# A change to a kernel

A Trainium2 kernel in Tile for eight cores. Each change is traced through the code before it is run; then its result is given, and at the end why.

## The inputs

From the reference program:

~~~python
D_MODEL = 1024
BATCH = 1
SEQ = 512
DEPTH = 1
PLE_DIM = 256
GLA_HEADS = 4
GLA_DK = D_MODEL // 8
GLA_DV = D_MODEL // 4
GLA_GATE_RANK = 16
GLA_GATE_TAU = 16.0
GLA_CHUNK = 64
MOBA_HEADS = 8
MOBA_DH = D_MODEL // 8
MOBA_BLOCK = 256
MOBA_TOPK = 3
MOBA_QCHUNK = 32
D_FF = 4 * D_MODEL
EPS = 1e-6
IN_SPLITS = (
    GLA_HEADS * GLA_DK,
    GLA_HEADS * GLA_DK,
    GLA_HEADS * GLA_DV,
    GLA_GATE_RANK,
    GLA_HEADS * GLA_DV,
    MOBA_HEADS * MOBA_DH,
    MOBA_HEADS * MOBA_DH,
    MOBA_HEADS * MOBA_DH,
    D_MODEL,
    D_MODEL,
)
N_IN = sum(IN_SPLITS)
kernel_name = 'hybrid_gla_moba_gated_block'
_drawn_inputs = setup_float32
def setup_float32(seed: int = 0) -> dict:
    key = jax.random.key(0)
    ks = jax.random.split(key, 20)
    def nrm(k, shape, fan_in, scale=1.0):
        return jax.random.normal(k, shape, jnp.float32) * (scale * fan_in ** -0.5)
    def gain(k, shape):
        return 1.0 + 0.05 * jax.random.normal(k, shape, jnp.float32)
    return {
        'x': jax.random.normal(ks[0], (BATCH, SEQ, D_MODEL), jnp.float32),
        'p': jax.random.normal(ks[1], (DEPTH, BATCH, SEQ, PLE_DIM), jnp.float32),
        'norm_mix': gain(ks[2], (DEPTH, D_MODEL)),
        'w_in': nrm(ks[3], (DEPTH, D_MODEL, N_IN), D_MODEL),
        'gla_gate_w2': nrm(ks[4], (DEPTH, GLA_GATE_RANK, GLA_HEADS * GLA_DK), GLA_GATE_RANK),
        'gla_gate_b': 0.1 * jax.random.normal(ks[5], (DEPTH, GLA_HEADS * GLA_DK), jnp.float32),
        'gla_out_norm': gain(ks[6], (DEPTH, GLA_HEADS, GLA_DV)),
        'moba_q_norm': gain(ks[7], (DEPTH, MOBA_DH)),
        'moba_k_norm': gain(ks[8], (DEPTH, MOBA_DH)),
        'w_branch_a': nrm(ks[9], (DEPTH, GLA_HEADS * GLA_DV, D_MODEL), GLA_HEADS * GLA_DV),
        'w_branch_b': nrm(ks[10], (DEPTH, MOBA_HEADS * MOBA_DH, D_MODEL), MOBA_HEADS * MOBA_DH),
        'w_out': nrm(ks[11], (DEPTH, D_MODEL, D_MODEL), D_MODEL, 0.5),
        'norm_mlp': gain(ks[12], (DEPTH, D_MODEL)),
        'w_up': nrm(ks[13], (DEPTH, D_MODEL, D_FF), D_MODEL),
        'w_down': nrm(ks[14], (DEPTH, D_FF, D_MODEL), D_FF, 0.5),
        'norm_ple': gain(ks[15], (DEPTH, D_MODEL)),
        'w_ple_gate': nrm(ks[16], (DEPTH, D_MODEL, D_MODEL), D_MODEL),
        'w_ple': nrm(ks[17], (DEPTH, PLE_DIM, D_MODEL), PLE_DIM, 0.5),
    }
def setup_float32(seed=0):
    import zlib
    import numpy as np
    out = dict(_drawn_inputs(seed))
    spreads = {}
    factors = {'norm_mix': 3.034,
     'gla_gate_w2': 3.316,
     'gla_gate_b': 7.771,
     'gla_out_norm': 6.732,
     'moba_q_norm': 8.0,
     'moba_k_norm': 8.0,
     'norm_ple': 200.0,
     'norm_mlp': 7.497,
     'p': 5.672,
     'w_ple_gate': 8.0,
     'w_ple': 5.676}
    for name, (base, spread) in spreads.items():
        noise = np.random.default_rng([zlib.crc32(name.encode()), seed]).standard_normal(out[name].shape)
        drawn = base * np.exp(spread * noise) if base else spread * noise
        out[name] = __import__('jax').numpy.asarray(drawn.astype(out[name].dtype))
    for name, factor in factors.items():
        out[name] = (out[name] * factor).astype(out[name].dtype)
    return out
def setup_inputs():
    return {k: jnp.asarray(v).astype(jnp.bfloat16) for k, v in setup_float32(0).items()}
~~~

## The kernel

This version passes the check below. Parts that the changes do not touch are left out, as marked.

~~~python
from contextlib import ExitStack
import numpy as np
from concourse import mybir
import concourse.bass as bass
BF = mybir.dt.bfloat16
FH = mybir.dt.float16
F32 = mybir.dt.float32
AF = mybir.ActivationFunctionType
ALU = mybir.AluOpType
C8 = ("core_a", "core_b", "hbm")
EPS = 1e-6
PLE_SCALE = 2.0 ** -5
DOWN = ((0, 1), (2, 3), (4, 5), (6,), (7,))
def input_shard_spec():
    return {
        "p": (None, None, C8, None),
        "gla_gate_w2": (None, None, ("core_a", "core_b")),
        "gla_gate_b": (None, ("core_a", "core_b")),
        "gla_out_norm": (None, ("core_a", "core_b"), None),
        "w_branch_a": (None, None, C8),
        "w_branch_b": (None, None, C8),
        "w_up": (None, None, C8),
        "w_down": (None, C8, None),
    }
def kernel(tc, ins, outs):
    nc = tc.nc
    V, S, G, T = nc.vector, nc.scalar, nc.gpsimd, nc.tensor
    out = outs[0]
    pid = nc.partition_id()
    def nosync(later, earlier, why):
        tc.add_manual_dep(later.ins if hasattr(later, "ins") else later, (earlier.ins if hasattr(earlier, "ins") else earlier).name,
                          mybir.DependencyInfo(mybir.DependencyClass.NoSync, mybir.DependencyReason.DATA), reason=why)
    def after(later, earlier, why):
        tc.add_manual_dep(later.ins if hasattr(later, "ins") else later, (earlier.ins if hasattr(earlier, "ins") else earlier).name,
                          mybir.DependencyInfo(mybir.DependencyClass.Sync, mybir.DependencyReason.DATA), reason=why)
    with tc.sbuf_pool(name="sb", bufs=1) as pool, tc.psum_pool(name="ps", bufs=1) as pp:
# ... lines 37 to 39 left out
        def sb(shape, dt, name, bufs=1):
            tag = shared.get(name, name)
            return pool.tile(shape, dt, name=name, tag=tag, bufs=nbufs.get(tag, bufs))
        def bank(shape=None, dt=F32):
            return pp.tile(shape or [128, 512], dt, name="bank", tag="bank", bufs=8)
        S.preload_act_table_set("natural_log_exp_and_others")
        ident = sb([128, 128], BF, "ident")
        G.memset(ident[:], 1.0)
        G.affine_select(out=ident[:], in_=ident[:], compare_op=ALU.is_equal, fill=0.0, base=0, pattern=[[-1, 128]], channel_multiplier=1)
        ones = sb([128, 128], BF, "ones")
        V.memset(ones[:], 1.0)
        x = ins["x"][0]
        vecm = sb([8, 128], BF, "vecm")
        xt = [sb([128, 1024], BF, f"xt{t}") for t in range(4)]
        for t in range(4):
            nc.sync.dma_start(out=xt[t][:], in_=x[t * 128:(t + 1) * 128, :])
            if t == 0:
                nc.sync.dma_start(out=vecm[:], in_=ins["norm_mix"].rearrange("o (k p) -> (o k) p", p=128))
        w_in = ins["w_in"][0].rearrange("(k p) c -> p k c", p=128)
        hq = pid // 2
        wlr = sb([128, 8, 16], BF, "wlr")
        def wblk(name, off, by, n=128):
            t = sb([128, 8, n], BF, name)
            nc.sync.dma_start(out=t[:], in_=w_in[:, :, bass.ds(by * n + off, n)])
            return t
        per_core = np.stack([2.0 ** (-np.arange(1, 9, dtype=np.float64)), np.arange(8) % 2], axis=1)
        slope_t = nc.inline_tensor(np.repeat(per_core[:, None, :], 128, axis=1).astype(np.float32), name="slopes_c")
        slope = sb([128, 2], F32, "slope")
        nc.sync.dma_start(out=wlr[:], in_=w_in[:, :, 2048:2064])
        wmk = wblk("wmk", 4112, pid)
        wmq = wblk("wmq", 3088, pid)
        nc.sync.dma_start(out=slope[:], in_=slope_t[bass.ds(pid, 1), :, :].rearrange("o p c -> p (o c)"))
        wgk = wblk("wgk", 512, hq)
        wgq = wblk("wgq", 0, hq)
        wgv = wblk("wgv", 1024, hq, 256)
        wgr = wblk("wgr", 2064, hq, 256)
# ... lines 76 to 79 left out
        def paced(t, src):
            d = nc.sync.dma_start(out=t, in_=src)
            if len(chain) >= 3:
                after(d, chain[-3], "pace")
            if chain:
                nosync(d, chain[-1], "order")
            chain.append(d)
            return d
# ... lines 88 to 94 left out
        po = sb([64, 256], BF, "po")
        nc.sync.dma_start(out=po[:], in_=ins["p"][0, 0])
        xo = sb([64, 1024], BF, "xo")
        nc.sync.dma_start(out=xo[:], in_=x[bass.ds(pid * 64, 64), :])
        def wfull(name, key, kt, cols, split):
            t = sb([128, kt, cols], BF, name)
            src = ins[key][0].rearrange("(k p) c -> p k c", p=128)
            n = kt // split
            ds = [paced(t[:, i * n:(i + 1) * n, :], src[:, i * n:(i + 1) * n, :]) for i in range(split)]
            return t, ds
        wo = sb([128, 8, 1024], BF, "wo")
        wo_src = ins["w_out"][0].rearrange("(k p) c -> p k c", p=128)
        def load_wo(k0, k1, gate=None):
            for k in range(k0, k1):
                d = paced(wo[:, k:k + 1, :], wo_src[:, k:k + 1, :])
                if gate is not None and k == k0:
                    after(d, gate, "exchange first")
# ... lines 112 to 115 left out
        G.dma_start(out=w2[:], in_=ins["gla_gate_w2"][0])
        for nme, r0, n in rows:
            src = ins[nme]
            src = src[:, :] if len(src.shape) == 2 else src[0]
            G.dma_start(out=vec[r0:r0 + n, :], in_=src.rearrange("o (k p) -> (o k) p", p=128))
        def const(v, name):
            t = sb([128, 1], F32, name)
            V.memset(t[:], v)
            return t
        c_eps = const(EPS, "c_eps")
        c_one = const(1.0, "c_one")
        c_ple = const(float(np.log(0.5 / PLE_SCALE)), "c_ple")
        smask = sb([128, 4, 64], F32, "smask")
        G.memset(smask[:], 1.0)
        G.memset(smask[:, :, 0:1], 0.0)
        gmask = sb([128, 128], BF, "gmask")
        G.memset(gmask[:], 1.0)
        G.affine_select(out=gmask[:], in_=gmask[:], compare_op=ALU.is_ge, fill=0.0, base=0, pattern=[[1, 128]], channel_multiplier=-1)
        G.affine_select(out=gmask[:, 64:128], in_=gmask[:, 64:128], compare_op=ALU.is_ge, fill=0.0, base=-64, pattern=[[0, 64]], channel_multiplier=1)
        bias = sb([128, 512], F32, "bias")
        G.iota(bias[:], pattern=[[1, 512]], base=-384, channel_multiplier=-1, allow_small_or_imprecise_dtypes=True)
        G.tensor_scalar(out=bias[:], in0=bias[:], scalar1=slope[:, 0:1], scalar2=-1.0, op0=ALU.mult, op1=ALU.mult)
        G.affine_select(out=bias[:], in_=bias[:], compare_op=ALU.is_ge, fill=1e30, base=384, pattern=[[-1, 512]], channel_multiplier=1)
        rs = sb([128, 8, 256], BF, "rs")
        ra = [sb([128, 8, 256], FH, f"ra{i}") for i in range(2)]
        rb = [sb([128, 8, 256], FH, f"rb{i}") for i in range(2)]
# ... lines 142 to 146 left out
        with tc.collective(replica_groups=[list(range(8))], shared_outs=[t[:] for t in recv], sems=len(recv) + 2) as cc, ExitStack() as ctx:
            sem = {id(t): s for t, s in zip(recv[:-2], cc.sems)}
            s_f = cc.sems[len(recv) - 2:]
            def exchange(dst, src, kind):
                nd = len(dst.shape)
                fl = {3: lambda a: a[:], 4: lambda a: a[:].rearrange("p r a t -> p r (a t)")}
                d = fl[nd](dst)
                s = sem[id(dst)]
                if kind == "a2a":
                    cc.remote_dma_broadcast_einops(d, fl[len(src.shape)](src), remote_sem=s, rearrange="R p S f -> S p R f")
                else:
                    cc.remote_dma_broadcast_einops(d, src, remote_sem=s, repeat="R p f -> S p R f")
                cc.wait_inc(s, 16, acquire=[dst[:]])
            def send_half(i, u):
                us = slice(u * 64, u * 64 + 64)
                s = s_f[i * 2 + u]
                cc.remote_dma_broadcast_einops(rf[i][us], fo[i][us], remote_sem=s, repeat="R p f -> S p R f")
                cc.wait_inc(s, 16, acquire=[rf[i][us]])
            eng = {mybir.EngineType.PE, mybir.EngineType.Activation, mybir.EngineType.DVE}
            ctx.enter_context(tc.manual_schedule(engines=eng))
            pwarm = bank([128, 128])
            def warm(n):
                for i in range(n):
                    T.matmul(pwarm[:], ones[:], ones[:], start=True, stop=True)
# ... lines 171 to 175 left out
            gmix = sb([128, 8], F32, "gmix")
            junk = [sb([128, 1024], BF, "junk", 2) for t in range(4)]
            def ss_act(t):
                S.activation(junk[t][:], xt[t][:], AF.Square, accum_out=ss[t][:])
            def ss_vec(t, e):
                e.scalar_tensor_tensor(out=junk[t][:], in0=xt[t][:], scalar=1.0, in1=xt[t][:], op0=ALU.mult, op1=ALU.mult, accum_out=ss[t][:])
            pvm = bank([128, 8], BF)
            T.transpose(pvm[:], vecm[:], ident[0:8, 0:8])
            V.tensor_copy(gmix[:], pvm[:])
            ss_act(0)
            for t in range(4):
                pt = [bank([128, 4, 128], BF) for i in range(2)]
                for k in range(8):
                    T.transpose(pt[k // 4][:, k % 4, :], xt[t][:, k * 128:(k + 1) * 128], ident[:])
                tsl = slice(t * 128, (t + 1) * 128)
                for i in range(2):
                    if i == 0 or t == 0:
                        V.tensor_tensor(out=hT[i][:, :, tsl], in0=pt[i][:], in1=gmix[:, i * 4:i * 4 + 4].unsqueeze(2).to_broadcast([128, 4, 128]), op=ALU.mult)
                    else:
                        for k in range(4):
                            S.activation(hT[i][:, k, tsl], pt[i][:, k, :], AF.Identity, scale=gmix[:, 4 + k:5 + k])
            warm(18)
            ss_vec(1, V)
            ss_act(2)
            ss_vec(3, V)
            lnms = sb([128, 4], F32, "lnms")
            r1 = sb([128, 4], F32, "r1")
            r2 = sb([128, 4], F32, "r2")
# ... lines 204 to 209 left out
            De = sb([128, 4, 128], BF, "De")
            Dr = sb([128, 4, 128], FH, "Dr")
            for t in range(4):
                G.tensor_scalar(out=De[:, t, :], in0=ident[:], scalar1=ms[:, t:t + 1], scalar2=128 * EPS, op0=ALU.mult, op1=ALU.mult)
            for t in range(4):
                G.tensor_scalar(out=Dr[:, t, :], in0=identh[:], scalar1=r1[:, t:t + 1], scalar2=1.0, op0=ALU.mult, op1=ALU.mult)
            def hk(k):
                return hT[k // 4][:, k % 4, :]
            zt = pid % 2
            def ho(k, t=None):
                return hT[k // 4][:, k % 4, bass.ds(zt * 256, 256) if t is None else bass.ds(zt * 256 + t * 128, 128)]
            def own(a, n):
                return a[:, bass.ds(zt * n, n)]
            def proj(w, tile=None, fill=None):
                tile = tile if tile is not None else bank()
                for k in range(8):
                    T.matmul(tile[:], w[:, k, :], hk(k), start=(k == 0), stop=(k == 7))
                    if fill and k in fill:
                        fill[k]()
                return tile
            def sumsq(sq):
                p = bank()
                T.matmul(p[:], ones[:], sq[:], start=True, stop=False, skip_group_check=True)
                for t in range(4):
                    T.matmul(p[:, t * 128:(t + 1) * 128], ones[:], De[:, t, :], start=False, stop=True, skip_group_check=True)
                return p
            gl = sb([128, 2, 16], FH, "gl")
            glrT = sb([16, 256], FH, "glrT")
# ... lines 238 to 246 left out
            ngb = sb([128, 1], F32, "ngb")
            sqk = sb([128, 512], BF, "sq", 2)
            sqq = sb([128, 512], BF, "sq", 2)
            pmk = bank()
            for k in range(4):
                T.matmul(pmk[:], wmk[:, k, :], hk(k), start=(k == 0), stop=False)
            plr = bank([128, 2, 16])
            for t in range(2):
                for k in range(8):
                    T.matmul(plr[:, t, :], ho(k, t), wlr[:, k, :], start=(t == 0 and k == 0), stop=(k == 7), skip_group_check=True)
            V.tensor_tensor(out=gl[:], in0=plr[:], in1=own(r1, 2).unsqueeze(2).to_broadcast([128, 2, 16]), op=ALU.mult)
            def f_glrT():
                pglr = bank([16, 256], FH)
                for t in range(2):
                    T.transpose(pglr[:, t * 128:(t + 1) * 128], gl[:, t, :], identh[:])
                V.tensor_copy(glrT[:], pglr[:])
                pv = bank([128, 5], BF)
                T.transpose(pv[:], vec[:], ident[0:5, 0:5])
                V.tensor_copy(vc[:], pv[:])
                V.tensor_scalar(out=nqg[:], in0=vc[:, 1:2], scalar1=-1.0, scalar2=None, op0=ALU.mult)
                V.tensor_scalar(out=ngb[:], in0=vc[:, 0:1], scalar1=-1.0, scalar2=None, op0=ALU.mult)
            def f_z():
                pz = bank([128, 256])
                T.matmul(pz[:], w2[:], glrT[:], start=True, stop=True)
                V.tensor_scalar(out=mz[:], in0=pz[:], scalar1=vc[:, 0:1], scalar2=0.0, op0=ALU.add, op1=ALU.min)
                V.scalar_tensor_tensor(out=az[:], in0=mz[:], scalar=2.0, in1=pz[:], op0=ALU.mult, op1=ALU.subtract)
            def f_ssk():
                p = sumsq(sqk)
                S.activation(az[:], az[:], AF.Exp, bias=ngb[:])
                S.activation(rk[:], p[:], AF.Ln, scale=1.0 / 128)
                S.activation(az[:], az[:], AF.Ln, bias=c_one[:])
                S.activation(rk[:], rk[:], AF.Exp, scale=-0.5)
            for k in range(4, 8):
                T.matmul(pmk[:], wmk[:, k, :], hk(k), start=False, stop=(k == 7))
            S.activation(sqk[:], pmk[:], AF.Square)
            pmq = proj(wmq, fill={1: f_glrT, 3: f_z, 4: f_ssk})
            V.tensor_sub(mz[:], mz[:], az[:])
            V.tensor_tensor_scan(out=cz[:], data0=smask[:].rearrange("p a b -> p (a b)"), data1=mz[:], initial=0.0, op0=ALU.mult, op1=ALU.add)
            V.scalar_tensor_tensor(out=kn[:], in0=pmk[:], scalar=vc[:, 2:3], in1=rk[:], op0=ALU.mult, op1=ALU.mult)
            S.activation(sqq[:], pmq[:], AF.Square)
            eb = sb([128, 256], F32, "eb")
# ... lines 288 to 295 left out
            def proj_own(w):
                tile = bank([128, 256])
                for k in range(8):
                    T.matmul(tile[:], w[:, k, :], ho(k), start=(k == 0), stop=(k == 7))
                return tile
            pk = proj_own(wgk)
            pq = bank([128, 256])
            for k in range(8):
                T.matmul(pq[:], wgq[:, k, :], ho(k), start=(k == 0), stop=(k == 7))
                if k == 3:
                    pssq = sumsq(sqq)
            S.activation(enb[:], cz[:], AF.Exp, scale=-1.0 / 16)
            S.activation(eb[:], cz[:], AF.Exp, scale=1.0 / 16)
            S.activation(dec[:], cz[:].rearrange("p (n c) -> p n c", c=64)[:, :, 63], AF.Exp, scale=1.0 / 16)
            S.activation(rq[:], pssq[:], AF.Ln)
# ... lines 311 to 319 left out
            vt1 = sb([128, 4, 128], FH, "vt1")
            def gproj(pt, t):
                for k in range(8):
                    T.matmul(pt[:, t, :], ho(k, t), wgv[:, k, :], start=(t == 0 and k == 0), stop=(k == 7), skip_group_check=True)
            def mproj(pt, t):
                for k in range(8):
                    T.matmul(pt[:, t, :], hk(k)[:, t * 128:(t + 1) * 128], wmv[:, k, :], start=(t == 0 and k == 0), stop=(k == 7), skip_group_check=True)
            P = [sb([128, 512], BF, "P", 4) for i in range(4)]
            rsum = [sb([128, 1], F32, "rsum", 4) for i in range(4)]
            dgp = [sb([128, 128], BF, "dgp", 4) for i in range(4)]
            nmx = [sb([128, 1], F32, "nmx", 4) for i in range(4)]
            sc = [sb([128, 512], F32, "sc", 2) for i in range(4)]
            PT = [sb([128, 512], BF, "PT", 4) for i in range(4)]
            R = [sb([128, 256], BF, f"R{n}") for n in range(4)]
            AT = sb([128, 2, 128], BF, "AT")
            sS = sb([128, 256], BF, "sS")
            rB = sb([128, 512], F32, "rB")
            kd = sb([128, 2, 128], BF, "kd")
            def scores(i):
                w = (i + 1) * 128
                psc = bank()
                T.matmul(psc[:, 0:w], qn[:, i * 128:(i + 1) * 128], kn[:, 0:w], start=True, stop=True)
                return psc
            def softmax(i, psc):
                w = (i + 1) * 128
                V.tensor_tensor_reduce(out=sc[i][:, 0:w], in0=psc[:, 0:w], in1=bias[:, 384 - i * 128:512], scale=1.0, scalar=3e38, op0=ALU.add, op1=ALU.min, accum_out=nmx[i][:])
                S.activation(P[i][:, 0:w], sc[i][:, 0:w], AF.Exp, bias=nmx[i][:], scale=-1.0, accum_out=rsum[i][:])
            def inv(i):
                V.reciprocal(rsum[i][:], rsum[i][:])
                G.tensor_scalar(out=dgp[i][:], in0=ident[:], scalar1=rsum[i][:], scalar2=1.0, op0=ALU.mult, op1=ALU.mult)
            def f_kdT():
                pkt = bank([128, 256], BF)
                for t in range(2):
                    T.transpose(pkt[:, t * 128:(t + 1) * 128], kdT[:, t * 128:(t + 1) * 128], ident[:])
                S.copy(kd[:], pkt[:].rearrange("p (t c) -> p t c", t=2))
            def f_A():
                pA = bank([128, 256])
                for t in range(2):
                    o = slice(t * 128, (t + 1) * 128)
                    T.matmul(pA[:, o], kdT[:, o], qdT[:, o], start=True, stop=True)
                return pA
# ... lines 361 to 366 left out
            pgr = bank([128, 2, 256])
            def grproj(i, k0, k1):
                for k in range(k0, k1):
                    T.matmul(pgr[:, i, :], wgr[:, k, i * 128:(i + 1) * 128], ho(k), start=(i == 0 and k == 0), stop=(k == 7), skip_group_check=True)
            pkv = [bank(), bank()]
            for n in range(4):
                t, o = n // 2, (n % 2) * 64
                T.matmul(pkv[n % 2][:, t * 256:(t + 1) * 256], kd[o:o + 64, t, :], vt0[o:o + 64, t, :], start=True, stop=True)
            S.copy(R[0][:], pkv[0][:, 0:256])
            softmax(0, psc[0])
            softmax(1, psc[1])
            for n in range(1, 4):
                t = n // 2
                V.scalar_tensor_tensor(out=R[n][:], in0=R[n - 1][:], scalar=dec[:, n - 1:n], in1=pkv[n % 2][:, t * 256:(t + 1) * 256], op0=ALU.mult, op1=ALU.add)
            lasts = V.tensor_scalar(out=sS[:], in0=R[3][:], scalar1=dec[:, 3:4], scalar2=None, op0=ALU.mult)
            exchange(rs, sS[:], "ag")
            load_wo(2, 4, lasts)
            def f_rB():
                prb = bank()
                for t in range(4):
                    T.matmul(prb[:, t * 128:(t + 1) * 128], ones[:], Dr[:, t, :], start=True, stop=True)
                S.copy(rB[:], prb[:])
            def f_PT(i):
                ppt = bank()
                for j in range(i + 1):
                    T.matmul(ppt[:, j * 128:(j + 1) * 128], P[i][:, j * 128:(j + 1) * 128], dgp[i][:], start=True, stop=True)
                w = (i + 1) * 128
                S.copy(PT[i][:, 0:w], ppt[:, 0:w])
            softmax(2, psc[2])
            inv(0)
            inv(1)
            grproj(0, 0, 4)
            psc3 = scores(3)
            grproj(0, 4, 8)
            f_rB()
            grproj(1, 0, 4)
            pA = f_A()
            grproj(1, 4, 8)
            softmax(3, psc3)
            V.tensor_tensor(out=AT[:], in0=pA[:].rearrange("p (t c) -> p t c", t=2), in1=gmask[:].unsqueeze(1).to_broadcast([128, 2, 128]), op=ALU.mult)
            inv(2)
            gx = sb([128, 2, 256], F32, "gx", 2)
# ... lines 409 to 412 left out
            mproj(pmv, 1)
            f_PT(0)
            f_PT(1)
            mproj(pmv, 2)
            mproj(pmv, 3)
            V.tensor_tensor(out=vt1[:], in0=pmv[:], in1=r1[:].unsqueeze(2).to_broadcast([128, 4, 128]), op=ALU.mult)
            f_PT(2)
            Sin = sb([128, 256], BF, "Sin")
            V.tensor_scalar(out=Sin[:], in0=rs[:, bass.ds(hq * 2, 1), :].rearrange("p o c -> p (o c)"), scalar1=slope[:, 1:2], scalar2=None, op0=ALU.mult)
            f_PT(3)
            oe = sb([128, 2, 256], F32, "oe")
            silu = sb([128, 2, 256], F32, "silu")
            pga = bank()
            sbb = [sb([128, 256], FH, f"sbb{i}") for i in range(2)]
            def gaproj(k0, k1):
                for k in range(k0, k1):
                    T.matmul(pga[:], wga[:, k, :], hk(k), start=(k == 0), stop=(k == 7))
            def pv(h):
                po_b = bank([128, 256])
                for i in (2 * h, 2 * h + 1):
                    o = slice((i % 2) * 128, (i % 2 + 1) * 128)
                    for j in range(i + 1):
                        T.matmul(po_b[:, o], vt1[:, j, :], PT[i][:, j * 128:(j + 1) * 128], start=(j == 0), stop=(j == i))
                V.tensor_copy(sbb[h][:], po_b[:])
                exchange(rb[h], sbb[h][:], "ag")
            gaproj(0, 2)
            pv(0)
# ... lines 440 to 446 left out
            for i in range(2):
                T.matmul(po_a[:, i, :], Sin[:, i * 128:(i + 1) * 128], qc[:].rearrange("p n c -> p (n c)"), start=False, stop=True, skip_group_check=True)
            sqo = sb([128, 2, 256], BF, "sqo")
            S.activation(sqo[:], po_a[:], AF.Square)
            pv(1)
            gaproj(2, 4)
            S.activation(oe[:], gx[:], AF.Exp, scale=-1.0)
            S.activation(oe[:], oe[:], AF.Ln, bias=c_one[:])
            S.activation(oe[:], oe[:], AF.Exp, scale=-1.0)
            V.tensor_mul(silu[:], oe[:], gx[:])
            pso = bank([128, 256])
            for i in range(2):
                T.matmul(pso[:], ones[:], sqo[:, i, :], start=(i == 0), stop=False, skip_group_check=True)
            for i in range(2):
                T.matmul(pso[:], ones[:], own(De, 2), start=False, stop=(i == 1), skip_group_check=True)
            r4 = sb([128, 256], F32, "r4")
            S.activation(r4[:], pso[:], AF.Ln, scale=1.0 / 256)
            S.activation(r4[:], r4[:], AF.Exp, scale=-0.5)
            S.preload_act_table_set("exp_and_others")
            gaproj(4, 8)
            sa = [sb([128, 256], FH, f"sa{i}") for i in range(2)]
            for i in range(2):
                V.tensor_mul(silu[:, i, :], silu[:, i, :], r4[:])
                lasta = V.scalar_tensor_tensor(out=sa[i][:], in0=po_a[:, i, :], scalar=vc[:, 3 + i:4 + i], in1=silu[:, i, :], op0=ALU.mult, op1=ALU.mult)
                exchange(ra[i], sa[i][:], "ag")
            load_wo(4, 8, lasta)
            wu = sb([128, 8, 512], BF, "wu")
            wu_src = ins["w_up"][0].rearrange("(k p) c -> p k c", p=128)
            def load_wu(q, gate=None):
                d = paced(wu[:, 2 * q:2 * q + 2, :], wu_src[:, 2 * q:2 * q + 2, :])
                if gate is not None:
                    after(d, gate, "exchange first")
            load_wu(0)
            ga = sb([128, 512], F32, "gx", 2)
            V.tensor_mul(ga[:], pga[:], rB[:])
            pgb = proj(wgb)
            tga = sb([128, 512], FH, "tga")
            S.activation(tga[:], ga[:], AF.Tanh, scale=0.5)
            gb = sb([128, 512], F32, "gx", 2)
            V.tensor_mul(gb[:], pgb[:], rB[:])
            tgb = sb([128, 512], FH, "tgb")
            S.activation(tgb[:], gb[:], AF.Tanh, scale=0.5)
            S.preload_act_table_set("natural_log_exp_and_others")
            pvl = bank([128, 16], BF)
            T.transpose(pvl[:], vecl[:], ident[0:16, 0:16])
            vl = sb([128, 16], F32, "vl")
            V.tensor_copy(vl[:], pvl[:])
# ... lines 494 to 512 left out
            for z in range(2):
                zs = slice(z * 256, z * 256 + 256)
                V.scalar_tensor_tensor(out=ya[:, zs], in0=tga[:, zs], scalar=1.0, in1=pya[z][:], op0=ALU.add, op1=ALU.mult)
            lastg = V.tensor_add(sy[:].rearrange("p r t -> p (r t)"), ya[:], yb[:])
            exchange(ry, sy, "a2a")
            load_wu(1, lastg)
            warm(20)
            px1 = [bank([128, 2, 64]) for i in range(4)]
            for m in range(8):
                T.matmul(px1[m // 2][:, m % 2, :], xo[:, m * 128:(m + 1) * 128], ident2[0:64, 0:64], start=(m % 2 == 0), stop=False, skip_group_check=True)
            x1 = sb([128, 8, 64], F32, "x1")
            x1g = [sb([128, 2, 64], FH, f"x1g{i}") for i in range(4)]
# ... lines 525 to 549 left out
            V.tensor_tensor(out=rmg[:], in0=rm[:].unsqueeze(1).to_broadcast([128, 8, 64]), in1=vl[:, 8:16].unsqueeze(2).to_broadcast([128, 8, 64]), op=ALU.mult)
            wd, wd_dmas = wfull("wd", "w_down", 4, 1024, 2)
            after(wd_dmas[0], rmi, "exchange first")
            wpl, _ = wfull("wpl", "w_ple", 2, 1024, 1)
            wpg, _ = wfull("wpg", "w_ple_gate", 8, 1024, 4)
            poT = sb([128, 2, 64], BF, "poT")
            ppo = bank([128, 128], BF)
            for k in range(2):
                T.transpose(ppo[:, k * 64:(k + 1) * 64], po[:, k * 128:(k + 1) * 128], ident[0:64, 0:64])
            V.tensor_copy(poT[:], ppo[:].rearrange("p (k t) -> p k t", k=2))
            pw = sb([128, 512], F32, "pw")
            pds = {}
            def embed():
                ppw = bank()
                for k in range(2):
                    for u in range(2):
                        T.matmul(ppw[u * 64:(u + 1) * 64, :], poT[:, k, :], wpl[:, k, u * 512:(u + 1) * 512], start=(k == 0), stop=(k == 1))
                S.mul(pw[:], ppw[:], 0.5)
                for c in (3, 4):
                    pds[c] = bank([128, 1, 64])
                    T.matmul(pds[c][:, 0, :], identf[:], x1s[:, c - 3, :], start=True, stop=False, skip_group_check=True)
            aT = sb([128, 4, 512], BF, "aT")
            pu = [bank() for f in range(4)]
# ... lines 573 to 584 left out
            def down(c):
                n = len(DOWN[c])
                if c == 4:
                    for h in range(2):
                        pt = bank([128, 256])
                        for f in range(4):
                            T.matmul(pt[:], wd[:, f, 896:1024], aT[:, f, h * 256:(h + 1) * 256], start=(f == 0), stop=(f == 3))
                        (S.copy if h == 0 else V.tensor_copy)(sd[c][:, 4 * h:4 * h + 4, 0, :], pt[:].rearrange("p (r t) -> p r t", t=64))
                else:
                    pt = [bank() for i in range(n)]
                    steps = [(i, f) for i in range(n) for f in range(4)]
                    if c == 0:
                        steps = [(i, f) for i in range(2) for f in range(3)] + [(0, 3), (1, 3)]
                    for i, f in steps:
                        m = DOWN[c][i]
                        T.matmul(pt[i][:], wd[:, f, m * 128:(m + 1) * 128], aT[:, f, :], start=(f == 0), stop=(f == 3))
                    for i in range(n):
                        (S.copy if i == 0 else V.tensor_copy)(sd[c][:, :, i, :], pt[i][:].rearrange("p (r t) -> p r t", t=64))
                exchange(rd[c], sd[c], "a2a")
            acc = {}
            def reduce(c):
                n = len(DOWN[c])
                cs = slice(DOWN[c][0], DOWN[c][-1] + 1)
                pd = pds[c] if c in pds else bank([128, n, 64])
                pdf = pd[:].rearrange("p m t -> p (m t)")
                for r in range(8):
                    T.matmul(pdf, ident[:], rd[c][:, r, :, :].rearrange("p m t -> p (m t)"), start=(r == 0 and c < 3), stop=(r == 7), skip_group_check=True)
                rmb = rm[:].unsqueeze(1).to_broadcast([128, n, 64])
                if c in pds:
                    V.tensor_tensor(out=x2b[:, cs, :], in0=pd[:], in1=rmb, op=ALU.mult)
                    S.activation(sq2[:, cs, :], x2b[:, cs, :], AF.Square)
                else:
                    t1 = sb([128, 2, 64], F32, "t1")
                    t2 = sb([128, 2, 64], F32, "t2")
                    V.tensor_tensor(out=t1[:], in0=pd[:], in1=rmb, op=ALU.mult)
                    V.tensor_tensor(out=t2[:], in0=pd[:], in1=rmg[:, cs, :], op=ALU.mult)
                    V.tensor_add(x2b[:, cs, :], t1[:], x1[:, cs, :])
                    V.tensor_add(x2g[:, cs, :], t2[:], x1l[:, cs, :])
                    S.activation(sq2[:, cs, :], x2b[:, cs, :], AF.Square)
            def reduce_g(c):
                cs = slice(DOWN[c][0], DOWN[c][-1] + 1)
                V.tensor_tensor(out=x2g[:, cs, :], in0=pds[c][:], in1=rmg[:, cs, :], op=ALU.mult)
            def gate(c):
                if c == 0:
                    acc["ppg"], acc["pss2"] = bank(), bank([128, 1])
                for k in DOWN[c]:
                    for u in range(2):
                        T.matmul(acc["pss2"][u * 64:(u + 1) * 64, :], sq2[:, k, :], ones[:, 0:1], start=(k == 0), stop=(k == 7), skip_group_check=True)
            def logits(c):
                for k in DOWN[c]:
                    for u in range(2):
                        T.matmul(acc["ppg"][u * 64:(u + 1) * 64, :], x2g[:, k, :], wpg[:, k, u * 512:(u + 1) * 512], start=(k == 0), stop=(k == 7), skip_group_check=True)
            def token_major():
                acc["px2"] = bank()
                for kk in range(8):
                    u, k = kk // 4, kk % 4
                    T.matmul(acc["px2"][u * 64:(u + 1) * 64, k * 128:(k + 1) * 128], x2b[:, kk, :], identh[:], start=True, stop=True, skip_group_check=True)
            down(0)
            embed()
            down(1)
            down(2)
            reduce(0)
# ... lines 647 to 664 left out
            token_major()
            px2, ppg, pss2 = acc["px2"], acc["ppg"], acc["pss2"]
            rp = sb([128, 1], F32, "rp")
            S.activation(rp[:], pss2[:], AF.Ln, bias=c_eps[:], scale=1.0 / 1024)
            S.activation(rp[:], rp[:], AF.Exp, scale=-0.5, bias=c_ple[:])
            S.preload_act_table_set("exp_and_others")
            base = sb([128, 512], F32, "base")
            V.tensor_add(base[:], px2[:], pw[:])
            fo = [sb([128, 256], BF, f"fo{i}") for i in range(2)]
            outv = out[0].rearrange("(r t) (u c) -> u t r c", t=64, u=2)
# ... lines 675 to 687 left out
~~~

## The check

Each version is built for the chip and then run in the instruction-level simulator with its race detector on. The run must end, and the outputs must be finite and agree with the reference within bounds. A version can fail by a data race, a semaphore race, a deadlock, NaN or inf, wrong values, a read of memory that it has not written, or a refusal by the build. The simulator fills memory that was never written with NaN and refuses most reads of bytes that still belong to an earlier tile. Tile gives a tile its slot at its first write; tiles of one tag take their slots in the order in which the code first writes them, while other ready work may be reordered; a deadlock over slots is found when the kernel is built.

## Change 1, to the kernel above

~~~diff
--- before.py
+++ after.py
@@ -51,7 +51,7 @@
         x = ins["x"][0]
         vecm = sb([8, 128], BF, "vecm")
         xt = [sb([128, 1024], BF, f"xt{t}") for t in range(4)]
-        for t in range(4):
+        for t in range(3):
             nc.sync.dma_start(out=xt[t][:], in_=x[t * 128:(t + 1) * 128, :])
             if t == 0:
                 nc.sync.dma_start(out=vecm[:], in_=ins["norm_mix"].rearrange("o (k p) -> (o k) p", p=128))
@@ -65,8 +65,9 @@
         per_core = np.stack([2.0 ** (-np.arange(1, 9, dtype=np.float64)), np.arange(8) % 2], axis=1)
         slope_t = nc.inline_tensor(np.repeat(per_core[:, None, :], 128, axis=1).astype(np.float32), name="slopes_c")
         slope = sb([128, 2], F32, "slope")
+        wmk = wblk("wmk", 4112, pid)
+        nc.sync.dma_start(out=xt[3][:], in_=x[384:512, :])
         nc.sync.dma_start(out=wlr[:], in_=w_in[:, :, 2048:2064])
-        wmk = wblk("wmk", 4112, pid)
         wmq = wblk("wmq", 3088, pid)
         nc.sync.dma_start(out=slope[:], in_=slope_t[bass.ds(pid, 1), :, :].rearrange("o p c -> p (o c)"))
         wgk = wblk("wgk", 512, hq)
@@ -122,9 +123,8 @@
             t = sb([128, 1], F32, name)
             V.memset(t[:], v)
             return t
-        c_eps = const(EPS, "c_eps")
         c_one = const(1.0, "c_one")
-        c_ple = const(float(np.log(0.5 / PLE_SCALE)), "c_ple")
+        c_mhalf = const(-0.5, "c_mhalf")
         smask = sb([128, 4, 64], F32, "smask")
         G.memset(smask[:], 1.0)
         G.memset(smask[:, :, 0:1], 0.0)
@@ -132,10 +132,6 @@
         G.memset(gmask[:], 1.0)
         G.affine_select(out=gmask[:], in_=gmask[:], compare_op=ALU.is_ge, fill=0.0, base=0, pattern=[[1, 128]], channel_multiplier=-1)
         G.affine_select(out=gmask[:, 64:128], in_=gmask[:, 64:128], compare_op=ALU.is_ge, fill=0.0, base=-64, pattern=[[0, 64]], channel_multiplier=1)
-        bias = sb([128, 512], F32, "bias")
-        G.iota(bias[:], pattern=[[1, 512]], base=-384, channel_multiplier=-1, allow_small_or_imprecise_dtypes=True)
-        G.tensor_scalar(out=bias[:], in0=bias[:], scalar1=slope[:, 0:1], scalar2=-1.0, op0=ALU.mult, op1=ALU.mult)
-        G.affine_select(out=bias[:], in_=bias[:], compare_op=ALU.is_ge, fill=1e30, base=384, pattern=[[-1, 512]], channel_multiplier=1)
         rs = sb([128, 8, 256], BF, "rs")
         ra = [sb([128, 8, 256], FH, f"ra{i}") for i in range(2)]
         rb = [sb([128, 8, 256], FH, f"rb{i}") for i in range(2)]
@@ -183,21 +179,38 @@
             T.transpose(pvm[:], vecm[:], ident[0:8, 0:8])
             V.tensor_copy(gmix[:], pvm[:])
             ss_act(0)
-            for t in range(4):
+            ss_act(1)
+            def xtrans(t, evict):
                 pt = [bank([128, 4, 128], BF) for i in range(2)]
                 for k in range(8):
                     T.transpose(pt[k // 4][:, k % 4, :], xt[t][:, k * 128:(k + 1) * 128], ident[:])
                 tsl = slice(t * 128, (t + 1) * 128)
                 for i in range(2):
-                    if i == 0 or t == 0:
+                    if evict[i] is V:
                         V.tensor_tensor(out=hT[i][:, :, tsl], in0=pt[i][:], in1=gmix[:, i * 4:i * 4 + 4].unsqueeze(2).to_broadcast([128, 4, 128]), op=ALU.mult)
                     else:
                         for k in range(4):
-                            S.activation(hT[i][:, k, tsl], pt[i][:, k, :], AF.Identity, scale=gmix[:, 4 + k:5 + k])
-            warm(18)
-            ss_vec(1, V)
-            ss_act(2)
-            ss_vec(3, V)
+                            S.activation(hT[i][:, k, tsl], pt[i][:, k, :], AF.Identity, scale=gmix[:, i * 4 + k:i * 4 + k + 1])
+            def hk(k):
+                return hT[k // 4][:, k % 4, :]
+            pmk = bank()
+            def mkproj(t, k0, k1):
+                for k in range(k0, k1):
+                    T.matmul(pmk[:, t * 128:(t + 1) * 128], wmk[:, k, :], hk(k)[:, t * 128:(t + 1) * 128], start=(t == 0 and k == 0), stop=(k == 7), skip_group_check=True)
+            xtrans(0, (V, V))
+            xtrans(1, (V, S))
+            xtrans(2, (V, S))
+            ss_vec(2, V)
+            mkproj(0, 0, 8)
+            mkproj(1, 0, 8)
+            mkproj(2, 0, 4)
+            xtrans(3, (V, S))
+            mkproj(2, 4, 8)
+            mkproj(3, 0, 8)
+            ssh = sb([128, 2], F32, "ssh")
+            V.scalar_tensor_tensor(out=junk[3][:, 0:512], in0=xt[3][:, 0:512], scalar=1.0, in1=xt[3][:, 0:512], op0=ALU.mult, op1=ALU.mult, accum_out=ssh[:, 0:1])
+            S.activation(junk[3][:, 512:1024], xt[3][:, 512:1024], AF.Square, accum_out=ssh[:, 1:2])
+            V.tensor_add(ss[3][:], ssh[:, 0:1], ssh[:, 1:2])
             lnms = sb([128, 4], F32, "lnms")
             r1 = sb([128, 4], F32, "r1")
             r2 = sb([128, 4], F32, "r2")
@@ -213,8 +226,6 @@
                 G.tensor_scalar(out=De[:, t, :], in0=ident[:], scalar1=ms[:, t:t + 1], scalar2=128 * EPS, op0=ALU.mult, op1=ALU.mult)
             for t in range(4):
                 G.tensor_scalar(out=Dr[:, t, :], in0=identh[:], scalar1=r1[:, t:t + 1], scalar2=1.0, op0=ALU.mult, op1=ALU.mult)
-            def hk(k):
-                return hT[k // 4][:, k % 4, :]
             zt = pid % 2
             def ho(k, t=None):
                 return hT[k // 4][:, k % 4, bass.ds(zt * 256, 256) if t is None else bass.ds(zt * 256 + t * 128, 128)]
@@ -227,11 +238,14 @@
                     if fill and k in fill:
                         fill[k]()
                 return tile
+            bias = sb([128, 512], F32, "bias")
+            G.iota(bias[:], pattern=[[1, 512]], base=-384, channel_multiplier=-1, allow_small_or_imprecise_dtypes=True)
+            G.tensor_scalar(out=bias[:], in0=bias[:], scalar1=slope[:, 0:1], scalar2=-1.0, op0=ALU.mult, op1=ALU.mult)
+            G.affine_select(out=bias[:], in_=bias[:], compare_op=ALU.is_ge, fill=1e30, base=384, pattern=[[-1, 512]], channel_multiplier=1)
             def sumsq(sq):
+                V.tensor_add(sq[:], sq[:], De[:].rearrange("p t c -> p (t c)"))
                 p = bank()
-                T.matmul(p[:], ones[:], sq[:], start=True, stop=False, skip_group_check=True)
-                for t in range(4):
-                    T.matmul(p[:, t * 128:(t + 1) * 128], ones[:], De[:, t, :], start=False, stop=True, skip_group_check=True)
+                T.matmul(p[:], ones[:], sq[:], start=True, stop=True)
                 return p
             gl = sb([128, 2, 16], FH, "gl")
             glrT = sb([16, 256], FH, "glrT")
@@ -247,9 +261,6 @@
             ngb = sb([128, 1], F32, "ngb")
             sqk = sb([128, 512], BF, "sq", 2)
             sqq = sb([128, 512], BF, "sq", 2)
-            pmk = bank()
-            for k in range(4):
-                T.matmul(pmk[:], wmk[:, k, :], hk(k), start=(k == 0), stop=False)
             plr = bank([128, 2, 16])
             for t in range(2):
                 for k in range(8):
@@ -276,10 +287,8 @@
                 S.activation(rk[:], p[:], AF.Ln, scale=1.0 / 128)
                 S.activation(az[:], az[:], AF.Ln, bias=c_one[:])
                 S.activation(rk[:], rk[:], AF.Exp, scale=-0.5)
-            for k in range(4, 8):
-                T.matmul(pmk[:], wmk[:, k, :], hk(k), start=False, stop=(k == 7))
             S.activation(sqk[:], pmk[:], AF.Square)
-            pmq = proj(wmq, fill={1: f_glrT, 3: f_z, 4: f_ssk})
+            pmq = proj(wmq, fill={1: f_glrT, 3: f_z, 5: f_ssk})
             V.tensor_sub(mz[:], mz[:], az[:])
             V.tensor_tensor_scan(out=cz[:], data0=smask[:].rearrange("p a b -> p (a b)"), data1=mz[:], initial=0.0, op0=ALU.mult, op1=ALU.add)
             V.scalar_tensor_tensor(out=kn[:], in0=pmk[:], scalar=vc[:, 2:3], in1=rk[:], op0=ALU.mult, op1=ALU.mult)
@@ -302,7 +311,7 @@
             pq = bank([128, 256])
             for k in range(8):
                 T.matmul(pq[:], wgq[:, k, :], ho(k), start=(k == 0), stop=(k == 7))
-                if k == 3:
+                if k == 5:
                     pssq = sumsq(sqq)
             S.activation(enb[:], cz[:], AF.Exp, scale=-1.0 / 16)
             S.activation(eb[:], cz[:], AF.Exp, scale=1.0 / 16)
@@ -347,6 +356,17 @@
             def inv(i):
                 V.reciprocal(rsum[i][:], rsum[i][:])
                 G.tensor_scalar(out=dgp[i][:], in0=ident[:], scalar1=rsum[i][:], scalar2=1.0, op0=ALU.mult, op1=ALU.mult)
+            def f_rB():
+                prb = bank()
+                for t in range(4):
+                    T.matmul(prb[:, t * 128:(t + 1) * 128], ones[:], Dr[:, t, :], start=True, stop=True)
+                S.copy(rB[:], prb[:])
+            def f_PT(i):
+                ppt = bank()
+                for j in range(i + 1):
+                    T.matmul(ppt[:, j * 128:(j + 1) * 128], P[i][:, j * 128:(j + 1) * 128], dgp[i][:], start=True, stop=True)
+                w = (i + 1) * 128
+                S.copy(PT[i][:, 0:w], ppt[:, 0:w])
             def f_kdT():
                 pkt = bank([128, 256], BF)
                 for t in range(2):
@@ -368,6 +388,7 @@
             def grproj(i, k0, k1):
                 for k in range(k0, k1):
                     T.matmul(pgr[:, i, :], wgr[:, k, i * 128:(i + 1) * 128], ho(k), start=(i == 0 and k == 0), stop=(k == 7), skip_group_check=True)
+            grproj(0, 0, 4)
             pkv = [bank(), bank()]
             for n in range(4):
                 t, o = n // 2, (n % 2) * 64
@@ -375,30 +396,18 @@
             S.copy(R[0][:], pkv[0][:, 0:256])
             softmax(0, psc[0])
             softmax(1, psc[1])
+            f_rB()
             for n in range(1, 4):
                 t = n // 2
                 V.scalar_tensor_tensor(out=R[n][:], in0=R[n - 1][:], scalar=dec[:, n - 1:n], in1=pkv[n % 2][:, t * 256:(t + 1) * 256], op0=ALU.mult, op1=ALU.add)
             lasts = V.tensor_scalar(out=sS[:], in0=R[3][:], scalar1=dec[:, 3:4], scalar2=None, op0=ALU.mult)
             exchange(rs, sS[:], "ag")
-            load_wo(2, 4, lasts)
-            def f_rB():
-                prb = bank()
-                for t in range(4):
-                    T.matmul(prb[:, t * 128:(t + 1) * 128], ones[:], Dr[:, t, :], start=True, stop=True)
-                S.copy(rB[:], prb[:])
-            def f_PT(i):
-                ppt = bank()
-                for j in range(i + 1):
-                    T.matmul(ppt[:, j * 128:(j + 1) * 128], P[i][:, j * 128:(j + 1) * 128], dgp[i][:], start=True, stop=True)
-                w = (i + 1) * 128
-                S.copy(PT[i][:, 0:w], ppt[:, 0:w])
+            load_wo(2, 5, lasts)
             softmax(2, psc[2])
             inv(0)
             inv(1)
-            grproj(0, 0, 4)
             psc3 = scores(3)
             grproj(0, 4, 8)
-            f_rB()
             grproj(1, 0, 4)
             pA = f_A()
             grproj(1, 4, 8)
@@ -413,6 +422,9 @@
             mproj(pmv, 1)
             f_PT(0)
             f_PT(1)
+            oe = sb([128, 2, 256], F32, "oe")
+            S.activation(oe[:], gx[:], AF.Exp, scale=-1.0)
+            S.activation(oe[:], oe[:], AF.Ln, bias=c_one[:])
             mproj(pmv, 2)
             mproj(pmv, 3)
             V.tensor_tensor(out=vt1[:], in0=pmv[:], in1=r1[:].unsqueeze(2).to_broadcast([128, 4, 128]), op=ALU.mult)
@@ -420,20 +432,21 @@
             Sin = sb([128, 256], BF, "Sin")
             V.tensor_scalar(out=Sin[:], in0=rs[:, bass.ds(hq * 2, 1), :].rearrange("p o c -> p (o c)"), scalar1=slope[:, 1:2], scalar2=None, op0=ALU.mult)
             f_PT(3)
-            oe = sb([128, 2, 256], F32, "oe")
+            S.activation(oe[:], oe[:], AF.Exp, scale=-1.0)
             silu = sb([128, 2, 256], F32, "silu")
             pga = bank()
             sbb = [sb([128, 256], FH, f"sbb{i}") for i in range(2)]
             def gaproj(k0, k1):
                 for k in range(k0, k1):
                     T.matmul(pga[:], wga[:, k, :], hk(k), start=(k == 0), stop=(k == 7))
+            lastb = []
             def pv(h):
                 po_b = bank([128, 256])
                 for i in (2 * h, 2 * h + 1):
                     o = slice((i % 2) * 128, (i % 2 + 1) * 128)
                     for j in range(i + 1):
                         T.matmul(po_b[:, o], vt1[:, j, :], PT[i][:, j * 128:(j + 1) * 128], start=(j == 0), stop=(j == i))
-                V.tensor_copy(sbb[h][:], po_b[:])
+                lastb.append(V.tensor_copy(sbb[h][:], po_b[:]))
                 exchange(rb[h], sbb[h][:], "ag")
             gaproj(0, 2)
             pv(0)
@@ -449,16 +462,13 @@
             sqo = sb([128, 2, 256], BF, "sqo")
             S.activation(sqo[:], po_a[:], AF.Square)
             pv(1)
+            load_wo(5, 7, lastb[1])
             gaproj(2, 4)
-            S.activation(oe[:], gx[:], AF.Exp, scale=-1.0)
-            S.activation(oe[:], oe[:], AF.Ln, bias=c_one[:])
-            S.activation(oe[:], oe[:], AF.Exp, scale=-1.0)
             V.tensor_mul(silu[:], oe[:], gx[:])
+            V.scalar_tensor_tensor(out=sqo[:, 0, :], in0=own(De, 2).rearrange("p t c -> p (t c)"), scalar=2.0, in1=sqo[:, 0, :], op0=ALU.mult, op1=ALU.add)
             pso = bank([128, 256])
-            for i in range(2):
-                T.matmul(pso[:], ones[:], sqo[:, i, :], start=(i == 0), stop=False, skip_group_check=True)
-            for i in range(2):
-                T.matmul(pso[:], ones[:], own(De, 2), start=False, stop=(i == 1), skip_group_check=True)
+            for i in (1, 0):
+                T.matmul(pso[:], ones[:], sqo[:, i, :], start=(i == 1), stop=(i == 0))
             r4 = sb([128, 256], F32, "r4")
             S.activation(r4[:], pso[:], AF.Ln, scale=1.0 / 256)
             S.activation(r4[:], r4[:], AF.Exp, scale=-0.5)
@@ -469,14 +479,14 @@
                 V.tensor_mul(silu[:, i, :], silu[:, i, :], r4[:])
                 lasta = V.scalar_tensor_tensor(out=sa[i][:], in0=po_a[:, i, :], scalar=vc[:, 3 + i:4 + i], in1=silu[:, i, :], op0=ALU.mult, op1=ALU.mult)
                 exchange(ra[i], sa[i][:], "ag")
-            load_wo(4, 8, lasta)
+            load_wo(7, 8, lasta)
+            wpl, _ = wfull("wpl", "w_ple", 2, 1024, 1)
             wu = sb([128, 8, 512], BF, "wu")
             wu_src = ins["w_up"][0].rearrange("(k p) c -> p k c", p=128)
             def load_wu(q, gate=None):
                 d = paced(wu[:, 2 * q:2 * q + 2, :], wu_src[:, 2 * q:2 * q + 2, :])
                 if gate is not None:
                     after(d, gate, "exchange first")
-            load_wu(0)
             ga = sb([128, 512], F32, "gx", 2)
             V.tensor_mul(ga[:], pga[:], rB[:])
             pgb = proj(wgb)
@@ -486,7 +496,6 @@
             V.tensor_mul(gb[:], pgb[:], rB[:])
             tgb = sb([128, 512], FH, "tgb")
             S.activation(tgb[:], gb[:], AF.Tanh, scale=0.5)
-            S.preload_act_table_set("natural_log_exp_and_others")
             pvl = bank([128, 16], BF)
             T.transpose(pvl[:], vecl[:], ident[0:16, 0:16])
             vl = sb([128, 16], F32, "vl")
@@ -515,8 +524,20 @@
                 V.scalar_tensor_tensor(out=ya[:, zs], in0=tga[:, zs], scalar=1.0, in1=pya[z][:], op0=ALU.add, op1=ALU.mult)
             lastg = V.tensor_add(sy[:].rearrange("p r t -> p (r t)"), ya[:], yb[:])
             exchange(ry, sy, "a2a")
-            load_wu(1, lastg)
-            warm(20)
+            load_wu(0, lastg)
+            load_wu(1)
+            ppo = bank([128, 128], BF)
+            for k in range(2):
+                T.transpose(ppo[:, k * 64:(k + 1) * 64], po[:, k * 128:(k + 1) * 128], ident[0:64, 0:64])
+            poT = sb([128, 2, 64], BF, "poT")
+            V.tensor_copy(poT[:], ppo[:].rearrange("p (k t) -> p k t", k=2))
+            pw = sb([128, 512], F32, "pw")
+            warm(4)
+            ppw = bank()
+            for k in range(2):
+                for u in range(2):
+                    T.matmul(ppw[u * 64:(u + 1) * 64, :], poT[:, k, :], wpl[:, k, u * 512:(u + 1) * 512], start=(k == 0), stop=(k == 1))
+            S.mul(pw[:], ppw[:], 0.5)
             px1 = [bank([128, 2, 64]) for i in range(4)]
             for m in range(8):
                 T.matmul(px1[m // 2][:, m % 2, :], xo[:, m * 128:(m + 1) * 128], ident2[0:64, 0:64], start=(m % 2 == 0), stop=False, skip_group_check=True)
@@ -550,21 +571,9 @@
             V.tensor_tensor(out=rmg[:], in0=rm[:].unsqueeze(1).to_broadcast([128, 8, 64]), in1=vl[:, 8:16].unsqueeze(2).to_broadcast([128, 8, 64]), op=ALU.mult)
             wd, wd_dmas = wfull("wd", "w_down", 4, 1024, 2)
             after(wd_dmas[0], rmi, "exchange first")
-            wpl, _ = wfull("wpl", "w_ple", 2, 1024, 1)
             wpg, _ = wfull("wpg", "w_ple_gate", 8, 1024, 4)
-            poT = sb([128, 2, 64], BF, "poT")
-            ppo = bank([128, 128], BF)
-            for k in range(2):
-                T.transpose(ppo[:, k * 64:(k + 1) * 64], po[:, k * 128:(k + 1) * 128], ident[0:64, 0:64])
-            V.tensor_copy(poT[:], ppo[:].rearrange("p (k t) -> p k t", k=2))
-            pw = sb([128, 512], F32, "pw")
             pds = {}
-            def embed():
-                ppw = bank()
-                for k in range(2):
-                    for u in range(2):
-                        T.matmul(ppw[u * 64:(u + 1) * 64, :], poT[:, k, :], wpl[:, k, u * 512:(u + 1) * 512], start=(k == 0), stop=(k == 1))
-                S.mul(pw[:], ppw[:], 0.5)
+            def resid():
                 for c in (3, 4):
                     pds[c] = bank([128, 1, 64])
                     T.matmul(pds[c][:, 0, :], identf[:], x1s[:, c - 3, :], start=True, stop=False, skip_group_check=True)
@@ -595,7 +604,9 @@
                     steps = [(i, f) for i in range(n) for f in range(4)]
                     if c == 0:
                         steps = [(i, f) for i in range(2) for f in range(3)] + [(0, 3), (1, 3)]
-                    for i, f in steps:
+                    for j, (i, f) in enumerate(steps):
+                        if c == 0 and j == 2:
+                            resid()
                         m = DOWN[c][i]
                         T.matmul(pt[i][:], wd[:, f, m * 128:(m + 1) * 128], aT[:, f, :], start=(f == 0), stop=(f == 3))
                     for i in range(n):
@@ -640,7 +651,6 @@
                     u, k = kk // 4, kk % 4
                     T.matmul(acc["px2"][u * 64:(u + 1) * 64, k * 128:(k + 1) * 128], x2b[:, kk, :], identh[:], start=True, stop=True, skip_group_check=True)
             down(0)
-            embed()
             down(1)
             down(2)
             reduce(0)
@@ -665,9 +675,8 @@
             token_major()
             px2, ppg, pss2 = acc["px2"], acc["ppg"], acc["pss2"]
             rp = sb([128, 1], F32, "rp")
-            S.activation(rp[:], pss2[:], AF.Ln, bias=c_eps[:], scale=1.0 / 1024)
-            S.activation(rp[:], rp[:], AF.Exp, scale=-0.5, bias=c_ple[:])
-            S.preload_act_table_set("exp_and_others")
+            V.tensor_scalar(out=rp[:], in0=pss2[:], scalar1=(2 * PLE_SCALE) ** 2 / 1024, scalar2=EPS * (2 * PLE_SCALE) ** 2, op0=ALU.mult, op1=ALU.add)
+            G.tensor_tensor(out=rp[:], in0=rp[:], in1=c_mhalf[:], op=ALU.pow)
             base = sb([128, 512], F32, "base")
             V.tensor_add(base[:], px2[:], pw[:])
             fo = [sb([128, 256], BF, f"fo{i}") for i in range(2)]
~~~

### Trace

1. The diff, hunk by hunk:
   - `xt[3]` loads after `wmk`; `c_eps` and `c_ple` go, `c_mhalf` comes.
   - `bias` moves down.
   - `xtrans`, `mkproj` and an early `pmk` replace the transpose loop; `warm(18)` goes; the fourth sum of squares is split through `ssh`.
   - `sumsq` adds `De` into `sq` on VectorE; fills move to k=5.
   - `f_rB`, `f_PT`, half of `grproj(0)` and the `oe` steps move earlier.
   - `load_wo` is cut 2-5, 5-7, 7-8; `wpl` is loaded earlier; `load_wu(0)` moves behind `lastg`.
   - `sqo` takes `2*De`, and `pso` has two matmuls.
   - `poT` and `pw` come before `px1`; `resid()` runs inside `down(0)`.
   - `rp` is computed on VectorE and GpSimd; two table preloads go.

2. Inputs. Does row block 3 still arrive? The loop covers t=0..2, and `x[384:512, :]` fills `xt[3]`, 128 rows. `wmk` is loaded once, before `mkproj`. Four tiles, four writers, so this closes.

3. `junk` has 2 slots for 4 tiles. First writes come in the order `ss_act(0)`, `ss_act(1)`, `ss_vec(2)`, then VectorE's half of `junk[3]`. Could `junk[3]` block? It needs a free slot, and `junk[1]`'s is free after ScalarE's second Square, which stands before every eviction on ScalarE and needs only `xt[1]`. ScalarE's half writes columns 512:1024, disjoint from VectorE's 0:512. `ssh[:, 0:1]` and `ssh[:, 1:2]` are both written before `V.tensor_add(ss[3][:], ...)` reads them. Closed.

4. `xtrans`. The scale is `gmix[:, i * 4 + k:i * 4 + k + 1]`; for i=1, k=3 that is column 7, as before. Order of bank claims: `pvm`, two for t=0, two for t=1, two for t=2, `pmk`, two for t=3: ten, plus `pwarm` if an unseen line warms earlier. With 8 slots, the late ones need `pvm` and the first `pt` tiles back. Those are read by VectorE copies already queued, which need no later TensorE work. TensorE waits but no cycle forms.

5. `mkproj`. Does a single start serve four column ranges? t=0, k=0 has `start=True` on columns 0:128; the Trainium skill's PSUM page says this clears the written bits of the whole 2 KiB bank on the written quadrants. At t=1, k=0, columns 128:256 have clear bits, so the write overwrites and k=1..7 add. The middle trip `mkproj(2, 0, 4)` reads `hT[0]` only; the transposes of t=3 then go to other banks; `mkproj(2, 4, 8)` continues with set bits. The last trip, t=3, k=7, ends columns 384:512. Every element gets eight products. `hk` is now defined above its first use.

6. `sumsq`. Before, `ones` times `De[:, t, :]` added 128·EPS·ms of each column. Adding diagonal `De` to `sq` first puts that same term on one partition of each column, and the ones matmul sums it. Rounding to bf16 touches one element in 128, and the EPS term is tiny. Is there a queue cycle? In `f_ssk` the VectorE add follows `mz` and `az`, whose `pz` was issued at k=3; TensorE then waits for the add at k=5. The add needs `sqk` from a ScalarE Square issued before `proj(wmq)`, and `De` from GpSimd. `sqq` is alike in the `pq` loop; VectorE lines 288-295 are left out. No printed line points backwards.

7. `bias` is now made after `De` and `Dr` on GpSimd. It needs `slope`, a plain load; its first printed reader is `softmax(0)`, well below. Closed.

8. `f_rB` earlier. Printed claims near it: `psc[0..2]` 3, `pgr` 1, `pkv` 2, `prb` 1, `pwarm` at most 1, so 8. If a slot is short, `psc[0]` frees after VectorE's `softmax(0)`, queued earlier and independent of `prb`. `Dr` is written by GpSimd long before. `S.copy(rB[:], prb[:])` follows the two Exps, which need only VectorE's `softmax` steps.

9. `oe` earlier. Does `gx` hold data? It is created just above lines 409-412, which are left out and presumably hold its writer; the new Exp follows them, and the Tile dependency orders the read. Exp, Ln, Exp remain in order on ScalarE, and the table preload of Exp/Tanh still comes after `r4`. `V.tensor_mul(silu...)` follows all three.

10. `sqo`. The two old `De` matmuls added it twice; scalar 2.0 does that once. `own(De, 2).rearrange("p t c -> p (t c)")` is [128,256], adjacent in the row. Matmul i=1 has start, i=0 has stop; the sum covers both.

11. Weight chain. `load_wo` slices 2,3,4 then 5,6 then 7 cover what 2..7 did. `lastb[1]` exists after `pv(1)`. The order is `wo` 7, `wpl`, `wu` 0 gated by `lastg`, `wu` 1. Could `ppw` wait on a load that waits on `ppw`? `wpl` stands before the `lastg` gate, and the gates `lasts`, `lastb[1]` and `lasta` are earlier VectorE work. The `shared` map is left out, so the slot behind `wpl` cannot be settled; the printed order shows no later owner.

12. Banks before `px1`: `pwarm`, `ppo`, `ppw`, four `px1`: seven. `ppo` frees on the VectorE copy, `ppw` on `S.mul`. `poT` is written before its matmuls, `pw` before `base`.

13. `resid()` at j=2: `pt[0]` is open, then `pds[3]` and `pds[4]`, then `pt[1]` at j=3: four banks beside `pu`'s four and perhaps `pwarm`. If short, TensorE waits for a `pu` bank; the aT code, left out, precedes the `down(0)` call. `pds` keeps `stop=False` partials in its own banks, and `reduce(3)` and `reduce(4)` continue with `start=False`.

14. `rp`. ((ss/1024+EPS)·(2·PLE_SCALE)²)^-0.5 equals 0.5/PLE_SCALE times the old root. VectorE reads PSUM once; GpSimd sees only SBUF `rp` and `c_mhalf`, both [128,1], so the rule that GpSimd cannot touch PSUM holds. Whether pow is accepted there the Trainium skill does not say. No printed line uses `c_eps` or `c_ple` any more.

15. Removed table preloads. The Trainium skill's ScalarE page says the back end puts a load before any activation that needs one; the final `exp_and_others` set is already active after the Tanh pair unless hidden lines switch it.

16. Weighing. No certain fault appears. The riskiest new access is `mkproj`'s four interleaved column groups in one bank, closed by the single `start=(t == 0 and k == 0)`. Residual doubt lies in the left-out `shared` map, unseen users of `c_eps`, and pow on GpSimd. The forecast is a pass.

Verdict before the run: it passes the check (chance of passing: 80 in 100).

### Result

The version passed the check.

## Why change 1 passed

A near version deadlocked:

~~~text
concourse.bass_interp.DeadlockException: Deadlock detected!
Tile ss3_226 (needed by I-333, InstTensorTensor from kernel.py::213) is waiting for a slot of tag 'ss3' (without tag= or offset=, a tile's tag is its name) of pool 'sb' (bufs=1); all of that tag's slots are held by ss3_330.
If the tiles on a line above must be live at the same time, raise bufs= for their tag or give some of them another tag.
Core 0, ins I-338, InstTensorScalarPtr from kernel.py::219 deadlocked waiting for instruction I-333, InstTensorTensor from kernel.py::213 to start in instruction I-338
[cut]
~~~

From that version to this one:

~~~diff
--- before.py
+++ after.py
@@ -208,8 +208,8 @@
             mkproj(2, 4, 8)
             mkproj(3, 0, 8)
-            ss3 = sb([128, 2], F32, "ss3")
-            V.scalar_tensor_tensor(out=junk[3][:, 0:512], in0=xt[3][:, 0:512], scalar=1.0, in1=xt[3][:, 0:512], op0=ALU.mult, op1=ALU.mult, accum_out=ss3[:, 0:1])
-            S.activation(junk[3][:, 512:1024], xt[3][:, 512:1024], AF.Square, accum_out=ss3[:, 1:2])
-            V.tensor_add(ss[3][:], ss3[:, 0:1], ss3[:, 1:2])
+            ssh = sb([128, 2], F32, "ssh")
+            V.scalar_tensor_tensor(out=junk[3][:, 0:512], in0=xt[3][:, 0:512], scalar=1.0, in1=xt[3][:, 0:512], op0=ALU.mult, op1=ALU.mult, accum_out=ssh[:, 0:1])
+            S.activation(junk[3][:, 512:1024], xt[3][:, 512:1024], AF.Square, accum_out=ssh[:, 1:2])
+            V.tensor_add(ss[3][:], ssh[:, 0:1], ssh[:, 1:2])
             lnms = sb([128, 4], F32, "lnms")
             r1 = sb([128, 4], F32, "r1")
~~~

The place that could most easily have broken is the tag of the new two-column tile. In `sb`, a tile's tag is `shared.get(name, name)`, so a name that is not remapped is its own tag, and with the default `bufs=1` that tag has one slot. The new tile is `ssh = sb([128, 2], F32, "ssh")`; the printed lines show no other tile of that name, so its slot is its own.

The near version differs only in that name: `ss3`. Its message says that `ss3_226` waits for a slot of tag `ss3` with `bufs=1`, "all of that tag's slots are held by ss3_330". So two tiles carried the name. The waiting one is needed by I-333, a TensorTensor of line 213, which by the diff's line numbers is `V.tensor_add(ss[3][:], ...)`, whose output is `ss[3]`. The creation of `ss` is left out, but this add touches only two tiles, and the two-column one got its slot at its first write, before the add; so the waiting tile is `ss[3]`, and its tag is `ss3`.

The cycle is then plain. The two-column tile holds the only slot, being written by the accumulator outputs first. It cannot be released before the add has read it, and the add cannot write `ss[3]` before the slot is released. I-338 only waits behind I-333. With `ssh` the add reads one tag and writes another, and nothing circles. The rule, one tag sharing its `bufs` slots, comes from `sb` and from the message.

The trace in hindsight. The forecast was right, but step 3 never reached the place that mattered. It checked `junk` slots and the two column ranges and closed with "both written before `V.tensor_add(ss[3][:], ...)` reads them", without testing the tag of `ssh` against the names of the left-out `ss` tiles.

Step 4's order of bank claims holds too: `pmk = bank()` is called before `xtrans(0, (V, V))`, but its first write is in `mkproj(0, 0, 8)`, between t=2 and t=3, and the listed claims make 1+2+2+2+1+2 = 10.

Steps 6, 9, 11, 13 and 15 rested on left-out lines; step 14 left pow on GpSimd open. The pass settles these for the simulator, except which table set is active in step 15; the chip is not run.

To carry over. When a change adds a named tile to a one-slot pool, check its name, after any remapping, against every generated name such as an indexed list, above all when one instruction reads the new tile and writes the other.
